# A change to a kernel

A Trainium2 kernel in Tile. Each change is traced through the code before it is run; then its result is given, and at the end why.

## The inputs

From the reference program:

~~~python
D_MODEL = 1024
BATCH = 1
SEQ = 512
DEPTH = 1
D_MIX = D_MODEL
HEAD_SIZE = 64
RWKV_DIM = D_MIX // 2
RWKV_HEADS = RWKV_DIM // HEAD_SIZE
POOL_DIM = D_MIX - RWKV_DIM
POOL_WINDOWS = (2, 4, 8, 16)
POOL_GROUPS = len(POOL_WINDOWS)
POOL_GROUP_DIM = POOL_DIM // POOL_GROUPS
DECAY_LORA = max(32, int(round(1.8 * D_MODEL ** 0.5 / 32)) * 32)
AAA_LORA = max(32, int(round(1.8 * D_MODEL ** 0.5 / 32)) * 32)
GATE_LORA = max(32, int(round(0.6 * D_MODEL ** 0.8 / 32)) * 32)
N_DIR = 2
RWKV_IN = 3 * RWKV_DIM + N_DIR * DECAY_LORA + N_DIR * AAA_LORA + GATE_LORA
D_IN = RWKV_IN + POOL_DIM
RWKV_SPLITS = (RWKV_DIM, 2 * RWKV_DIM, 3 * RWKV_DIM,
               3 * RWKV_DIM + N_DIR * DECAY_LORA,
               3 * RWKV_DIM + N_DIR * DECAY_LORA + N_DIR * AAA_LORA)
GN_EPS = 64e-5
RMS_EPS = 1e-5
N_KEYS = 128
N_EXPERTS = N_KEYS * N_KEYS
PEER_HEADS = 8
PEER_TOPK = 16
PEER_QDIM = 256
PEER_KHALF = PEER_QDIM // 2
PEER_BLOCK = 128
DEPTH_2 = 2
CHUNK = 64
def setup_inputs(seed=0):
    out = dict(first_inputs(seed))
    for name, value in second_inputs(seed + 1).items():
        if name != "x":
            out[name + "_2"] = value
    return out
def setup_inputs(seed=0):
    import zlib
    import numpy as np
    out = dict(_drawn_inputs(seed))
    spreads = {}
    factors = {'mem_norm_2': 8.0,
     'gla_gate_b_2': 3.506,
     'gla_out_norm_2': 13.565,
     'mem_qk_norm_2': 8.0,
     'conv_b_2': 2.848}
    for name, (base, spread) in spreads.items():
        noise = np.random.default_rng([zlib.crc32(name.encode()), seed]).standard_normal(out[name].shape)
        drawn = base * np.exp(spread * noise) if base else spread * noise
        out[name] = __import__('jax').numpy.asarray(drawn.astype(out[name].dtype))
    for name, factor in factors.items():
        out[name] = (out[name] * factor).astype(out[name].dtype)
    return out
~~~

## The kernel

This version passes the check below. Parts that the changes do not touch are left out, as marked.

~~~python
from contextlib import ExitStack
import math
import numpy as np
import concourse.bass as bass
import concourse.tile as tile
from concourse import mybir
F32 = mybir.dt.float32
F32R = mybir.dt.float32r
BF16 = mybir.dt.bfloat16
U32 = mybir.dt.uint32
AF = mybir.ActivationFunctionType
ALU = mybir.AluOpType
AX = mybir.AxisListType
PSUM = bass.MemoryType.PSUM
D = 1024
S = 512
NT = 4
KD = D // 128
CE = math.exp(-0.5)
def _cols(w, blocks):
    k = w.shape[0] // 128
# ... lines 22 to 27 left out
class Pack:
    def __init__(self):
        self.parts, self.at, self.n = [], {}, 0
    def add(self, name, v):
# ... lines 32 to 35 left out
        self.parts.append(a.reshape(c, 128).T)
        self.at[name] = self.n
# ... lines 38 to 40 left out
def layout1(i):
    f = np.float32
    o = {}
    o["x"] = i["x"].reshape(S, D)
# ... lines 45 to 47 left out
    pk.add("mu0", mu[0])
    pk.add("mu1", mu[1])
# ... lines 50 to 53 left out
    pk.add("k_a", i["k_a"][0])
# ... lines 55 to 58 left out
    o["pv1"] = pk.array()
# ... lines 60 to 86 left out
    rc = np.zeros((128, 4, S), f)
    for g, w in enumerate((2, 4, 8, 16)):
        cnt = np.clip(t + w // 2, 0, S) - np.clip(t - w // 2, 0, S)
        rc[:, g] = (1.0 / cnt).astype(f)
    c["rc"] = rc.reshape(128, 4 * S)
    at, n, parts = {}, 0, []
    for k, v in c.items():
        at[k] = (n, v.shape[1])
        n += v.shape[1]
        parts.append(v)
    o["cst1"] = np.concatenate(parts, axis=1)
    return o, {"pv1": pk.at, "cst1": at}
class Ctx:
    pass
def mm3(nc, out, l, r, start, stop):
    nc.tensor.matmul(out=out, lhsT=l[0], rhs=r[0], start=start, stop=False)
    nc.tensor.matmul(out=out, lhsT=l[0], rhs=r[1], start=False, stop=False)
    nc.tensor.matmul(out=out, lhsT=l[1], rhs=r[0], start=False, stop=stop)
def split(nc, hi, lo, src, eng=None):
    nc.scalar.activation(out=hi, in_=src, func=AF.Copy)
    (eng or nc.vector).tensor_tensor(out=lo, in0=src, in1=hi.bitcast(F32), op=ALU.subtract)
def rsqrt(nc, pool, m):
    V = nc.vector
    r = pool.tile(list(m.shape), F32, name="rsq_r")
    t = pool.tile(list(m.shape), F32, name="rsq_t")
    nc.scalar.activation(out=r, in_=m, func=AF.Sqrt)
    V.reciprocal(out=r, in_=r)
    V.tensor_tensor(out=t, in0=m, in1=r, op=ALU.mult)
    V.scalar_tensor_tensor(out=t, in0=t, scalar=-0.5, in1=r, op0=ALU.mult, op1=ALU.mult)
    V.scalar_tensor_tensor(out=t, in0=t, scalar=1.5, in1=r, op0=ALU.add, op1=ALU.mult)
    return t
def norm_rows(g, x, wbc, eps, out, small):
# ... lines 119 to 122 left out
    nc.gpsimd.tensor_scalar(out=m, in0=ss, scalar1=1.0 / x.shape[-1], scalar2=eps, op0=ALU.mult, op1=ALU.add)
    r = small.tile([128, 1], F32, tag="rstd", name="rstd")
    nc.gpsimd.tensor_tensor(out=r, in0=m, in1=g.negh[:, 0:1], op=ALU.pow)
    nc.vector.scalar_tensor_tensor(out=out, in0=x, scalar=r, in1=wbc, op0=ALU.mult, op1=ALU.mult)
def transpose_split(g, xn, hT, tb, ps, tag):
    nc = g.nc
    for h in range(2):
        pt = ps.tile([128, 4, 128], F32, tag=tag, name="ptr")
        for q in range(4):
            nc.tensor.transpose(out=pt[:, q], in_=xn[:, (4 * h + q) * 128:(4 * h + q + 1) * 128], identity=g.ident)
        split(nc, hT[0][:, 4 * h:4 * h + 4, tb * 128:(tb + 1) * 128], hT[1][:, 4 * h:4 * h + 4, tb * 128:(tb + 1) * 128], pt)
def norm_hT(g, w_row, eps, hT, ps, tag, src=None, side="left", tiles=range(4)):
    nc, tc = g.nc, g.tc
# ... lines 136 to 149 stand in the diff
def load_split(g, pool, src, shape, tag, eng=None, rawtag="raw", dma=None):
    nc = g.nc
    raw = pool.tile(shape, F32, tag=rawtag, name="raw")
    (dma or nc.sync).dma_start(out=raw, in_=src)
    hi = pool.tile(shape, F32R, tag=tag + "h", name=tag + "h")
    lo = pool.tile(shape, F32R, tag=tag + "l", name=tag + "l")
    split(nc, hi, lo, raw, eng)
    return hi, lo
def setup(g, I):
    nc = g.nc
    g.negh = g.cpool.tile([128, 8], F32, name="negh")
    nc.vector.memset(g.negh, -0.5)
    g.ident = g.cpool.tile([128, 128], F32, name="ident")
    a, n = g.at["cst1"]["ident"]
    nc.sync.dma_start(out=g.ident, in_=I["cst1"][:, a:a + n])
def scratch(g, dp):
    g.vnat = dp.tile([2, S, 512], F32, name="vnat")
    g.vts = dp.tile([4, 128, S], F32, name="vts")
    g.spill = dp.tile([2, 2, 2, 128, 1024], F32, name="spill")
    g.rkk = dp.tile([4, 128, 3, S], F32, name="rkk")
    g.yg = dp.tile([4, 4, 128, S], F32, name="yg")
    g.scr = dp.tile([2, 3, 2, 2, 8, 4160], F32, name="scr")
def mixer(g, I):
    nc, tc = g.nc, g.tc
    V, A, G = nc.vector, nc.scalar, nc.gpsimd
    es = ExitStack()
# ... lines 176 to 209 stand in the diff
        w.ps = es.enter_context(tc.tile_pool(name="w_ps", bufs=2, space=PSUM))
        w.pi = es.enter_context(tc.tile_pool(name="w_pi", bufs=2, space=PSUM))
        w.pr = es.enter_context(tc.tile_pool(name="w_pr", bufs=1, space=PSUM))
        mid = es.enter_context(ExitStack())
# ... lines 214 to 220 stand in the diff
            w.e = tmp.enter_context(tc.tile_pool(name="w_e", bufs=1, reuse_waits="tile"))
            w.msc = const(kp, "msc", [128, 128])
            w.mlv = const(kp, "mlv", [128, 2, 64])
            w.bo = const(kp, "bo", [128, 128])
            w.lora = []
            for nm in ("w_up_l", "a_up_l"):
                t = kp.tile([128, 512], F32, name=nm)
# ... lines 228 to 253 stand in the diff
                            if b:
                                kt, kk = (w.e.tile([128, 2, S], F32, tag=n, name="kt") for n in ("sg", "kd"))
                            else:
                                kt, kk = (w.e.tile([128, 2, S], F32, tag=n, name="kt") for n in ("BK0", "BK1"))
                        if b < 4:
                            dst = kt[:, b % 2]
                        elif b >= 14:
                            dst = tp.tile([128, 528], F32, tag=("pp", "rc")[b - 14], name="gd")[:m, 0:S]
                        else:
                            dst = tp.tile([128, S], F32, tag="sh", name="sh", bufs=2)
                        q, cc = slice(0, m), n0 // 128
                        A.activation(out=dst, in_=p[:m], func=AF.Copy, scale=c0[q, cc:cc + 1])
                        V.scalar_tensor_tensor(out=dst[:, 1:], in0=p[:m, :S - 1], scalar=col("mu0", cc, q), in1=dst[:, 1:],
                                               op0=ALU.mult, op1=ALU.add)
                        V.scalar_tensor_tensor(out=dst[:, :S - 1], in0=p[:m, 1:], scalar=col("mu1", cc, q),
# ... lines 269 to 275 left out
                        if b in (4, 5):
                            f, t = (AF.Tanh, w.wdT) if b == 4 else (AF.Copy, w.adT)
                            A.activation(out=t[0:64], in_=dst[0:64], func=f)
                            A.activation(out=t[64:128, ::-1], in_=dst[64:128], func=f)
                        if b >= 14:
                            A.activation(out=dst, in_=dst, func=AF.Tanh, scale=0.5)
                            G.tensor_scalar(out=dst, in0=dst, scalar1=0.5, scalar2=0.5, op0=ALU.mult, op1=ALU.add)
                            gd.append(dst)
                        if 10 <= b < 14:
# ... lines 285 to 288 left out
                            for d, src in ((0, dst), (1, vr)):
                                pt = w.pr.tile([128, 4, 128], F32, tag="r", name="ptr")
                                for c in range(4):
                                    nc.tensor.transpose(out=pt[:, c], in_=src[:, c * 128:(c + 1) * 128], identity=g.ident)
# ... lines 293 to 295 left out
                    else:
# ... lines 297 to 310 left out
                        rc = tp.tile([128, 528], F32, tag="rc", name="rc")[:, 0:S]
                        a, _ = ca["rc"]
                        nc.sync.dma_start(out=rc, in_=I["cst1"][:, a + i * S:a + (i + 1) * S])
                        pw = tp.tile([128, 128], F32, tag="pw", name="pw")
                        nc.sync.dma_start(out=pw, in_=I["pool_w_l"][:, i * 128:(i + 1) * 128])
                        V.tensor_tensor(out=rc, in0=cur[:, 8:8 + S], in1=rc, op=ALU.mult)
                        V.tensor_tensor(out=rc, in0=rc, in1=pp[:, 8:8 + S], op=ALU.subtract)
                        p2 = pm.tile([128, S], F32, tag="mm", name="pmm")
                        nc.tensor.matmul(out=p2, lhsT=pw, rhs=rc, start=True, stop=True)
                        yf = tp.tile([128, S], F32, tag="sh", name="yf", bufs=2)
                        A.activation(out=yf, in_=p2, func=AF.Copy, scale=col("psc", i))
# ... lines 322 to 326 left out
                    if b == TERMS_AT[1]:
                        Ps.append(wkv_terms(g, w, 1))
# ... lines 329 to 354 left out
        for j in range(4):
            if j == 3:
# ... lines 357 to 360 left out
                def out_terms(half, ks, first, last, tbs=range(NT)):
                    for k in ks:
                        wo = load_w(g, op, I["w_out_l"][k * 128:(k + 1) * 128, half * 512:(half + 1) * 512], 512, k % 2)
                        for tb in tbs:
                            t = slice(tb * 128, (tb + 1) * 128)
                            mm3(nc, acc[half, tb], (ys[k][0][:, t], ys[k][1][:, t]), wo, first and k == ks[0], last and k == ks[-1])
                ys = {}
            wkv_chain(g, w, Ps[j])
            if j < 2:
                Ps.append(wkv_load(g, w, j + 2, w.p if j else p2, aR))
# ... lines 371 to 381 left out
        for tb in range(NT):
            acc[0, tb] = (w.ps, w.pi)[tb // 2].tile([128, S], F32, tag="pi"[tb // 2], name="acc")
        out_terms(0, early, True, False)
        for tb in range(3):
# ... lines 386 to 391 left out
        wo = [load_w(g, op, I["w_out_l"][384:512, half * 512:(half + 1) * 512], 512, half) for half in range(2)]
        for tb in range(NT):
            for half in range(2):
                t = slice(tb * 128, (tb + 1) * 128)
                mm3(nc, acc[half, tb], (ys[3][0][:, t], ys[3][1][:, t]), wo[half], False, True)
        res.close()
        xp = g.es.enter_context(tc.tile_pool(name="xp", bufs=1, **rt))
        g.x = xp.tile([128, NT, D], F32, name="x")
        g.hT = tuple(xp.tile([128, KD, S], F32R, name=f"hT{q}") for q in "hl")
        for tb in range(NT):
            nc.sync.dma_start(out=g.x[:, tb], in_=I["x"][tb * 128:(tb + 1) * 128, :])
            for half in range(2):
                xs = g.x[:, tb, half * 512:(half + 1) * 512]
                V.tensor_tensor(out=xs, in0=acc[half, tb], in1=xs, op=ALU.add)
def chunks(ap):
    return ap.rearrange("p (c t) -> p c t", c=8)
def rsqrt_wide(g, m, r, t):
    nc = g.nc
    nc.scalar.activation(out=r, in_=m, func=AF.Abs_reciprocal_sqrt)
    nc.vector.tensor_tensor(out=t, in0=m, in1=r, op=ALU.mult)
    nc.vector.scalar_tensor_tensor(out=t, in0=t, scalar=-0.5, in1=r, op0=ALU.mult, op1=ALU.mult)
    nc.vector.scalar_tensor_tensor(out=r, in0=t, scalar=1.5, in1=r, op0=ALU.add, op1=ALU.mult)
# ... lines 414 to 419 stand in the diff
    V, A = nc.vector, nc.scalar
    m = w.e.tile([128, 2, S], F32, tag="u", name="m")
    for jj in range(2):
        j = 2 * h + jj
        V.tensor_scalar(out=kk[:, jj], in0=kt[:, jj], scalar1=w.col("k_k", j), scalar2=None, op0=ALU.mult)
        sq = w.e.tile([128, S], F32, tag="u2", name="sq")
        A.activation(out=sq, in_=kk[:, jj], func=AF.Square)
        p = w.ps.tile([128, S], F32, tag="p", name="p")
        nc.tensor.matmul(out=p, lhsT=w.bo, rhs=sq, start=True, stop=True)
        V.tensor_scalar(out=m[:, jj], in0=p, scalar1=1e-24, scalar2=None, op0=ALU.max)
    r = w.e.tile([128, 2, S], F32, tag="y0", name="r")
    t = w.e.tile([128, 2, S], F32, tag="W", name="t")
    rsqrt_wide(g, m, r, t)
    V.tensor_tensor(out=kk, in0=kk, in1=r, op=ALU.mult)
# ... lines 434 to 450 left out
def wkv_terms(g, w, j, spill=None):
    nc = g.nc
    V, A, G = nc.vector, nc.scalar, nc.gpsimd
    tp, ps, col = w.e, w.ps, w.col
    P = None if spill is not None else wkv_set(g, w, j, w.p, w.a, tp)
# ... lines 456 to 459 left out
    rev = (slice(None), slice(None, None, -1))
    r, k, kk = ([rk[:, q][:, rev[d]] for d in range(2)] for q in range(3))
    for d in range(2):
        rows = slice(64 * d, 64 * d + 64)
        for t, lo, x in ((sg, 0, w.wdT), (a, 1, w.adT)):
            p = ps.tile([128, S], F32, tag="p", name="p")
            nc.tensor.matmul(out=p, lhsT=w.lora[lo][rows, j * 128:(j + 1) * 128], rhs=x[rows], start=True, stop=True)
            A.activation(out=t[:, d], in_=p, func=AF.Tanh, scale=0.5, bias=w.half[:, 8 * lo + 4 * d + j:8 * lo + 4 * d + j + 1])
        V.tensor_scalar(out=sg[:, d], in0=sg[:, d], scalar1=0.5, scalar2=0.5, op0=ALU.mult, op1=ALU.add)
# ... lines 469 to 473 left out
    for d in range(2):
        y, v = y0[:, d], u[:, d]
        V.scalar_tensor_tensor(out=v, in0=y, scalar=1.0, in1=v, op0=ALU.add, op1=ALU.mult)
        V.scalar_tensor_tensor(out=v, in0=v, scalar=-1.0, in1=y, op0=ALU.add, op1=ALU.add)
        V.scalar_tensor_tensor(out=v, in0=y, scalar=1.0, in1=v, op0=ALU.add, op1=ALU.mult)
        V.scalar_tensor_tensor(out=y, in0=v, scalar=-0.5, in1=y, op0=ALU.mult, op1=ALU.add)
        V.tensor_tensor_scan(out=v, data0=w.oz, data1=sg[:, d], initial=0.0, op0=ALU.mult, op1=ALU.add)
        G.tensor_copy(out=w.w1[:, d, ::64], in_=y0[:, d, ::64])
        G.memset(y0[:, d, ::64], 0.0)
        V.tensor_tensor_scan(out=W[:, d], data0=y, data1=w.w1[:, d], initial=0.0, op0=ALU.mult, op1=ALU.add)
    A.activation(out=u, in_=u, func=AF.Exp, scale=CE)
    A.activation(out=a, in_=a, func=AF.Identity, scale=0.5, bias=w.half[:, 16:17])
    kd, bT = sg, a
    for d in range(2):
        A.activation(out=kd[:, d], in_=a[:, d], func=AF.Identity, scale=col("k_a", j), bias=w.oka[:, j:j + 1])
        G.tensor_tensor(out=kd[:, d], in0=k[d], in1=kd[:, d], op=ALU.mult)
        G.tensor_tensor(out=bT[:, d], in0=kk[d], in1=a[:, d], op=ALU.mult)
    for d in range(2):
        V.tensor_tensor(out=y0[:, d], in0=W[:, d], in1=u[:, d], op=ALU.mult)
        V.scalar_tensor_tensor(out=y0[:, d], in0=y0[:, d], scalar=2.0, in1=u[:, d], op0=ALU.subtract, op1=ALU.mult, reverse0=True)
    G.tensor_copy(out=w.WC[j], in_=W[:, :, 63::64])
    for d in range(2):
# ... lines 496 to 498 left out
        V.scalar_tensor_tensor(out=AR[:, :, 1:64], in0=k3[:, :, 1:], scalar=-1.0, in1=W3[:, :, 0:63], op0=ALU.mult, op1=ALU.mult)
        V.tensor_scalar(out=AR[:, :, 0], in0=k3[:, :, 0], scalar1=-1.0, scalar2=None, op0=ALU.mult)
        for e in range(2):
            q = slice(64 * e, 64 * e + 64)
            V.tensor_tensor(out=BK[q, :, e], in0=b3[q], in1=y3[q], op=ALU.mult)
            (G if e else V).tensor_tensor(out=BK[q, :, 1 - e], in0=kd3[q], in1=y3[q], op=ALU.mult)
        (G if d else V).tensor_tensor(out=AR[:, :, 64:128], in0=chunks(r[d]), in1=W3, op=ALU.mult)
# ... lines 506 to 509 left out
    G.tensor_tensor(out=s, in0=kd[:, 0], in1=kd[:, 1, ::-1], op=ALU.add)
    V.scalar_tensor_tensor(out=s, in0=r[0], scalar=col("r_k", j), in1=s, op0=ALU.mult, op1=ALU.mult)
# ... lines 512 to 516 left out
def wkv_scores(g, w, P):
    nc = g.nc
    V, A = nc.vector, nc.scalar
    for d in range(2):
        for c in (0, 4):
            for e in range(2):
                q = slice(64 * e, 64 * e + 64)
# ... lines 524 to 527 left out
                V.tensor_tensor(out=P.sc[:, d, c:c + 4, e], in0=p, in1=w.msc[:, None, :].to_broadcast([128, 4, 128]), op=ALU.mult)
# ... lines 529 to 533 left out
def wkv_inverse(g, w, P):
    nc = g.nc
    V, A, G = nc.vector, nc.scalar, nc.gpsimd
    ps, ip, mp = w.pi, w.i, w.m
    E = [slice(0, 64), slice(64, 128)]
    ls, ts, tts = (g.scr[P.j % 2, q] for q in range(3))
    full = lambda scr, d, e: scr[d, e, :, 0:4096].rearrange("c (s t) -> s c t", s=64)
    diag = lambda scr: scr.rearrange("d e c x -> (d e c x)").rearrange("(p x) -> p x", p=128)[:, 0:1024].rearrange(
        "p (s t) -> p s t", t=64)[:, :, 0:16]
    for d in range(2):
        for e, q in enumerate(E):
# ... lines 545 to 551 left out
    for t in range(1, 16):
        V.tensor_tensor(out=pr[:, 0:t, 0:t], in0=X[:, 0:t, t:t + 1].rearrange("p s o -> p o s").to_broadcast([128, t, t]),
                        in1=Tb[:, 0:t, 0:t].rearrange("p s c -> p c s"), op=ALU.mult)
        V.tensor_reduce(out=Tb[:, t, 0:t], in_=pr[:, 0:t, 0:t], axis=AX.X, op=ALU.add)
    Tt = ip.tile([128, 16, 16], F32, tag="Tt", name="Tt")
    G.tensor_copy(out=Tt, in_=Tb.rearrange("p s t -> p t s"))
    T0 = ip.tile([128, 2, 8, 64], F32, tag="T0", name="T0")
    TT = P.TT
    for src, dr, dst in ((Tb, ts, T0), (Tt, tts, TT)):
        nc.sync.dma_start(out=diag(dr), in_=src)
        for d in range(2):
            for e, q in enumerate(E):
# ... lines 564 to 570 left out
    for lv in range(2):
        for d in range(2):
            C = mp.tile([128, 8, 64], F32, tag="C", name="C")
            for e, q in enumerate(E):
                (V if e else G).tensor_tensor(out=C[q], in0=P.sc[q, d, :, e, 0:64], in1=w.mlv[q, lv:lv + 1, :].to_broadcast([64, 8, 64]), op=ALU.mult)
            if lv == 1:
                for e, q in enumerate(E):
# ... lines 578 to 587 left out
def wkv_chain(g, w, P):
    nc = g.nc
    V, A, G = nc.vector, nc.scalar, nc.gpsimd
    pc, j = w.pc, P.j
    E = [slice(0, 64), slice(64, 128)]
# ... lines 593 to 598 left out
    for i in range(8):
# ... lines 600 to 613 left out
        for e, q in enumerate(E):
# ... lines 615 to 620 left out
        for e, q in enumerate(E):
            for d in range(2):
                nc.tensor.matmul(out=po[q, d, i % 4], lhsT=z[q, e, d], rhs=P.AR[d][q, i, 64:128], start=(i % 4 == 0 and d == 0), stop=False)
            if i < 7:
                sw = w.y.tile([128, 2, 64], F32, tag=f"sw{e}", name="sw")
                G.tensor_tensor(out=sw[q], in0=z[q, e], in1=P.WC[q, :, i:i + 1].to_broadcast([64, 2, 64]), op=ALU.mult)
                nxt[e].append(sw)
        for e, q in enumerate(E):
# ... lines 629 to 635 left out
        if i < 7:
            for e, q in enumerate(E):
# ... lines 638 to 640 left out
                if n is not None:
                    carry(n[q, e], e, nxt, i)
        for e, q in enumerate(E):
# ... lines 644 to 654 left out
def wkv_out(g, w, P):
    nc = g.nc
    V, A, G = nc.vector, nc.scalar, nc.gpsimd
    ps, tp, j, o = w.pr, w.g, P.j, P.oT
# ... lines 659 to 664 left out
    G.tensor_tensor(out=bn, in0=bn, in1=vt, op=ALU.mult)
    p = ps.tile([128, S], F32, tag="r", name="p")
    nc.tensor.matmul(out=p, lhsT=w.bo, rhs=o, start=True, stop=True)
    V.scalar_tensor_tensor(out=o, in0=p, scalar=-1.0 / 64, in1=o, op0=ALU.mult, op1=ALU.add)
# ... lines 669 to 672 left out
    V.tensor_scalar(out=m, in0=p, scalar1=1.0 / 64, scalar2=64e-5, op0=ALU.mult, op1=ALU.add)
# ... lines 674 to 676 left out
    V.tensor_tensor(out=r, in0=o, in1=r, op=ALU.mult)
    A.activation(out=r, in_=r, func=AF.Identity, scale=w.col("lnw", j), bias=w.col("lnb", j))
    V.tensor_tensor(out=r, in0=r, in1=bn, op=ALU.add)
    V.tensor_tensor(out=r, in0=r, in1=gt, op=ALU.mult)
# ... lines 681 to 691 left out
EARLY = 38
def layout2(i):
# ... lines 694 to 707 left out
    at, n, parts = {}, 0, []
    for k, v in c.items():
        at[k] = (n, v.shape[1])
        n += v.shape[1]
        parts.append(v)
    o["cst2"] = np.concatenate(parts, axis=1)
    return o, {"cst2": at}
def topk16(V, vals, idx, src, tmp):
    V.max(out=vals[:, 0:8], in_=src)
    V.max_index(out=idx[:, 0:8], in_max=vals[:, 0:8], in_values=src)
    V.match_replace(out=tmp, in_to_replace=vals[:, 0:8], in_values=src, imm_value=-3.0e38)
    V.max(out=vals[:, 8:16], in_=tmp)
    V.max_index(out=idx[:, 8:16], in_max=vals[:, 8:16], in_values=tmp)
def peer(g, I):
    nc, tc = g.nc, g.tc
    V, A, G = nc.vector, nc.scalar, nc.gpsimd
    es = ExitStack()
    with es:
        hp = es.enter_context(tc.tile_pool(name="p_h", bufs=1))
        hT = g.hT
        h3 = hp.tile([128, D], F32, name="h3")
# ... lines 729 to 731 left out
        up = es.enter_context(tc.tile_pool(name="p_u", bufs=2))
        wes = ExitStack()
        kp = wes.enter_context(tc.tile_pool(name="p_k", bufs=1))
        gateT = kp.tile([128, S], F32, name="gateT")
        i1s = kp.tile([128, S], F32, name="i1s")
        i2s = kp.tile([128, S], F32, name="i2s")
        iota = kp.tile([128, 128], F32, name="iota")
        G.iota(iota, pattern=[[1, 128]], base=0, channel_multiplier=0, allow_small_or_imprecise_dtypes=True)
        with tc.tile_pool(name="p_q", bufs=1) as qp:
            vals = qp.tile([128, NT, 16, 16], F32, name="vals")
            idx = qp.tile([128, NT, 16, 16], U32, name="idx")
            with tc.tile_pool(name="p_n", bufs=2) as np_, tc.tile_pool(name="p_n1", bufs=1) as n1, \
                    tc.tile_pool(name="p_ns", bufs=4) as small, \
                    tc.tile_pool(name="p_w", bufs=3) as wp, tc.tile_pool(name="p_ps", bufs=2, space=PSUM) as ps:
                wbc = n1.tile([128, D], F32, name="wbc")
# ... lines 747 to 749 left out
                for tb in range(NT):
                    xn = h3 if tb == 3 else np_.tile([128, D], F32, tag="xn", name="xn")
                    norm_rows(g, g.x[:, tb], wbc, 1e-5, xn, small)
                    transpose_split(g, xn, hT, tb, ps, "tr")
                for b in range(16):
                    hi, lo = load_split(g, wp, I["wq_l"][:, b * 1024:(b + 1) * 1024], [128, 1024], "wq", G)
                    p = ps.tile([128, S], F32, tag="mm", name="pmm")
                    for k in range(KD):
                        mm3(nc, p, (hi[:, k * 128:(k + 1) * 128], lo[:, k * 128:(k + 1) * 128]), (hT[0][:, k], hT[1][:, k]),
                            k == 0, k == KD - 1)
# ... lines 760 to 771 left out
            def first(j):
                hi, lo = load_split(g, up, I["u_l"][j], [128, 1024], "u", G if j < EARLY else V)
                p = sp_.tile([128, 512], F32, tag="S", name="S")[:, 0:TD]
                for k in range(KD):
                    mm3(nc, p, (hi[:, k * 128:(k + 1) * 128], lo[:, k * 128:(k + 1) * 128]), (hT[0][:, k, 0:TD], hT[1][:, k, 0:TD]),
                        k == 0, k == KD - 1)
                    if k < KD - 1:
# ... lines 779 to 792 left out
            with tc.tile_pool(name="p_t", bufs=2) as tp, tc.tile_pool(name="p_t1", bufs=1) as t1, \
                    tc.tile_pool(name="p_tp", bufs=2, space=PSUM) as ps, tc.tile_pool(name="p_ta", bufs=1, space=PSUM) as pa:
# ... lines 795 to 803 left out
                for tb in range(NT):
# ... lines 805 to 807 left out
                    for a, n in ((0, 16), (1, 8), (2, 5), (3, 4), (4, 3)):
                        o = TOPK_OFF[a]
                        G.tensor_tensor(out=cand[:, :, o:o + n], in0=v2[:, :, 0:n], in1=v1[:, :, a:a + 1].to_broadcast([128, 8, n]), op=ALU.add)
                    for a in (5, 6, 7):
                        o = TOPK_OFF[a]
                        G.tensor_tensor(out=cand[:, :, o:o + 2], in0=v2[:, :, 0:2], in1=v1[:, :, a:a + 1].to_broadcast([128, 8, 2]), op=ALU.add)
                    G.tensor_tensor(out=cand[:, :, 42:50], in0=v1[:, :, 8:16], in1=v2[:, :, 0:1].to_broadcast([128, 8, 8]), op=ALU.add)
# ... lines 815 to 820 left out
                    V.tensor_tensor(out=ga, in0=sc, in1=sc[:, :, 0:1].to_broadcast([128, 8, 16]), op=ALU.subtract)
# ... lines 822 to 825 left out
                    V.tensor_tensor(out=ga, in0=ga, in1=sm[:, :, None].to_broadcast([128, 8, 16]), op=ALU.mult)
# ... lines 827 to 835 left out
                    ts = slice(tb * 128, (tb + 1) * 128)
                    for q, dst in enumerate((posT, i1T, i2T, gateT)):
# ... lines 838 to 852 left out
                for s_, (src, dst) in enumerate(((i1T, i1s), (i2T, i2s))):
                    acc = pa.tile([128, S], F32, tag=f"acc{s_}", name=f"acc{s_}")
                    mks = []
                    for q in range(18):
                        if q < 16:
                            pb = ps.tile([128, S], F32, tag="pb", name="pb")
                            nc.tensor.matmul(out=pb, lhsT=bcq[:, q], rhs=src, start=True, stop=True)
                            mk = tp.tile([128, S], BF16, tag="mk", name="mk", bufs=4)
                            V.scalar_tensor_tensor(out=mk, in0=ab[:, s_], scalar=float(q), in1=pb, op0=ALU.is_equal, op1=ALU.mult)
                            mks.append(mk)
# ... lines 863 to 871 left out
        with tc.tile_pool(name="p_r", bufs=3) as rp, tc.tile_pool(name="p_st", bufs=2) as stp, \
                tc.tile_pool(name="p_rp", bufs=3, space=PSUM) as ps:
# ... lines 874 to 897 left out
        rows = es.enter_context(tc.tile_pool(name="p_rows", bufs=3, **pk))
# ... lines 899 to 902 left out
        out3 = one.tile([128, D], F32, name="out3")
# ... lines 904 to 970 left out
        with tc.tile_pool(name="p_fs", bufs=4) as small:
            wbc = rows.tile([128, D], F32, tag="r", name="wbc")
            nc.sync.dma_start(out=wbc, in_=I["nw"][2:3, :].partition_broadcast(128))
            for tb in (3, 0, 1, 2):
                src = out3
                if tb < 3:
                    src = rows.tile([128, D], F32, tag="r", name="src")
# ... lines 978 to 988 left out
def layout3(i):
    f = np.float32
    o, at = {}, {}
# ... lines 992 to 1027 left out
def setup3(g, I):
    nc = g.nc
    nv = I["pv3"].shape[1]
# ... lines 1031 to 1033 left out
def setup4(g, I):
    nc = g.nc
    V, A = nc.vector, nc.scalar
    lam_init = 0.8 - 0.6 * math.exp(-0.3 * 0)
    g.nlam = g.cpool.tile([128, 1], F32, name="nlam")
    with g.tc.tile_pool(name="lam", bufs=1) as tp:
# ... lines 1040 to 1042 left out
        V.tensor_tensor(out=lp, in0=lv[:, 0:4:2], in1=lv[:, 1:4:2], op=ALU.mult)
        le = tp.tile([128, 2], F32, name="le")
        V.tensor_reduce(out=le, in_=lp, axis=AX.X, op=ALU.add)
        A.activation(out=le, in_=le, func=AF.Exp)
        V.tensor_tensor(out=g.nlam, in0=le[:, 1:2], in1=le[:, 0:1], op=ALU.subtract)
        V.tensor_scalar(out=g.nlam, in0=g.nlam, scalar1=-lam_init, scalar2=None, op0=ALU.add)
    g.don = g.cpool.tile([128, 1], F32, name="don")
    V.tensor_scalar(out=g.don, in0=g.c3("don"), scalar1=1.0 - lam_init, scalar2=None, op0=ALU.mult)
    g.dq = g.cpool.tile([128, 1], F32, name="dq")
    V.tensor_scalar(out=g.dq, in0=g.c3("dqk0"), scalar1=0.125, scalar2=None, op0=ALU.mult)
    g.mqg = [g.cpool.tile([128, 1], F32, name=f"mqg{l}") for l in range(2)]
    for l in range(2):
        V.tensor_scalar(out=g.mqg[l], in0=g.c3(f"mqk{l}0"), scalar1=0.125, scalar2=None, op0=ALU.mult)
def head_rstd(g, small, rs, sq, n, w, eps):
# ... lines 1057 to 1059 left out
    nc.gpsimd.tensor_tensor(out=rs, in0=rs, in1=g.negh[:, 0:1].to_broadcast([128, n]), op=ALU.pow)
def load_w(g, wp, src, n, pool):
    nc = g.nc
    raw = wp.tile([128, n], F32, tag="raw", name="raw", bufs=3)
    nc.sync.dma_start(out=raw, in_=src)
    hi = wp.tile([128, n], F32R, tag="wh", name="wh")
    lo = wp.tile([128, n], F32R, tag="wl", name="wl")
    split(nc, hi, lo, raw, nc.gpsimd if pool else None)
    return hi, lo
def project(g, wT, hT, width, wp, ps, evac, tiles=range(4)):
    nc = g.nc
    ws = [load_w(g, wp, wT[:, k * width:(k + 1) * width], width, k % 2) for k in range(KD)]
    for tb in tiles:
        p = ps.tile([128, width], F32, tag="pj", name="pj")
        t = slice(tb * 128, (tb + 1) * 128)
        for k in range(KD):
            mm3(nc, p, (hT[0][:, k, t], hT[1][:, k, t]), ws[k], k == 0, k == KD - 1)
        evac(tb, p)
def layers_side(g, I, mT, up, gp, sp, small):
    nc = g.nc
    V, A, G = nc.vector, nc.scalar, nc.gpsimd
    psum = lambda shape: sp.tile(shape, F32, tag="S", name="pside")
# ... lines 1082 to 1089 left out
    nc.sync.dma_start(out=g.bscr, in_=bs[:, None, :].to_broadcast([6, 128, 640]))
    yield
    for l in range(2):
        wbc = up.tile([128, 1024], F32, tag="ul", name="mwbc")
        nc.sync.dma_start(out=wbc, in_=I["nw2"][3 * l + 2:3 * l + 3, :].partition_broadcast(128))
        for mt in range(2):
            xt = up.tile([128, 1024], F32, tag="raw", name="xin")
            nc.sync.dma_start(out=xt, in_=I["mem"][mt * 128:(mt + 1) * 128, :])
            xn = up.tile([128, 1024], F32, tag="uh", name="xn")
            norm_rows(g, xt, wbc, EPS2, xn, small)
# ... lines 1100 to 1106 left out
        for k in range(0, KD, 2):
            hi, lo = load_split(g, up, I[f"w_kv{l}"][k * 128:(k + 2) * 128].rearrange("(b p) n -> p b n", p=128), [128, 2, 512], "u")
            for b in range(2):
                for mt in range(2):
                    t = slice(mt * 128, (mt + 1) * 128)
                    mm3(nc, acc[mt], (mT[0][:, k + b, t], mT[1][:, k + b, t]), (hi[:, b], lo[:, b]), k + b == 0, k + b == KD - 1)
            yield
        kn = []
        for mt in range(2):
# ... lines 1116 to 1122 left out
            V.tensor_tensor(out=heads(sq), in0=heads(acc[mt][:, 0:256]), in1=rs[:, :, None].to_broadcast([128, 4, 64]), op=ALU.mult)
            kn.append(sq)
# ... lines 1125 to 1134 left out
def mem_queries(g, l, tb, v, mqT, tp, small, ps, gs):
    nc = g.nc
    V, A, G = nc.vector, nc.scalar, nc.gpsimd
# ... lines 1138 to 1141 left out
    V.tensor_tensor(out=heads(sq), in0=heads(v), in1=rs[:, :, None].to_broadcast([128, 4, 64]), op=ALU.mult)
# ... lines 1143 to 1146 left out
def cross(g, l, qT, kz, vm, yT, tp, small, pool):
    nc = g.nc
    V, A, G = nc.vector, nc.scalar, nc.gpsimd
    for j in range(2):
        PT = [tp.tile([128, 2, S], F32, tag="big", name="PT") for e in range(2)]
        for tb in range(NT):
            t = slice(tb * 128, (tb + 1) * 128)
            p = [pool["lg"].tile([128, 256], F32, tag="lg", name="lgm") for e in range(2)]
            mx = small.tile([128, 2], F32, tag="mx2", name="mx2")
            for e in range(2):
                r = slice(64 * e, 64 * e + 64)
# ... lines 1158 to 1179 left out
OUT_COLS = (slice(0, 384), slice(384, 768), slice(768, 1024))
def out_part(g, yT, w, ks, wp, ps):
# ... lines 1182 to 1184 left out
    def part(tb, c):
        t = slice(tb * 128, (tb + 1) * 128)
        p = ps.tile([128, 384], F32, tag="pj", name="po")[:, 0:c.stop - c.start]
        for k in ks:
            mm3(nc, p, (yT[k][0][:, t], yT[k][1][:, t]), ws[k, c.start], k == ks[0], k == ks[-1])
        xs = g.x[:, tb, c]
        nc.vector.tensor_tensor(out=xs, in0=p, in1=xs, op=ALU.add)
# ... lines 1192 to 1198 left out
        for tb in range(NT):
# ... lines 1200 to 1202 left out
def layer(g, I, l):
    nc, tc = g.nc, g.tc
    V, A, G = nc.vector, nc.scalar, nc.gpsimd
    g.tiles = range(4) if l else (3, 0, 1, 2)
    with ExitStack() as es:
        pool_ = lambda n, b, **k: es.enter_context(tc.tile_pool(name=n, bufs=b, reuse_waits="tile", **k))
        hT = g.hT
        wp = pool_("l_w", LW, side="right")
        pool = {n: pool_("l_p" + n, b, space=PSUM) for n, b in (("lg", 2), ("pw", 1), ("po", 1), ("oT", 1), ("pt", 1), ("pj", 2))}
        norm_hT(g, I["nw2"][3 * l:3 * l + 1, :], EPS2, hT, pool["lg"], "lg", side="right", tiles=g.tiles)
# ... lines 1213 to 1217 left out
        tp = pool_("l_t", 2)
# ... lines 1219 to 1223 left out
        yT = {k: tuple(hT[q][:, k] for q in range(2)) if k in last else
              tuple(yp.tile([128, S], F32R, name=f"y{k}{q}") for q in range(2)) for k in range(8)}
        (gla if l else diff)(g, I, l, es, hT, yT, kz, vm, mqT, gs, wp, tp, small, pool)
    conv_ffn(g, I, l)
def diff(g, I, l, es, hT, yT, kz, vm, mqT, gs, wp, tp, small, pool):
    nc, tc = g.nc, g.tc
    V, A, G = nc.vector, nc.scalar, nc.gpsimd
    if True:
# ... lines 1232 to 1235 left out
        def proj(h):
            def evac(tb, p):
                t = slice(tb * 128, (tb + 1) * 128)
# ... lines 1239 to 1245 left out
                V.tensor_tensor(out=heads(sq), in0=heads(qk), in1=rs[:, :, None].to_broadcast([128, 4, 64]), op=ALU.mult)
# ... lines 1247 to 1251 left out
            o = KD * (256 + 384 * h)
            project(g, I["w_d_l"][:, o:o + KD * 384], hT, 384, wp, pool["pj"], evac, g.tiles)
        def attend(h):
            oT = pool["oT"].tile([128, S], F32, tag="oT", name="oT")
            for tb in range(NT):
                t = slice(tb * 128, (tb + 1) * 128)
# ... lines 1258 to 1261 left out
                for m in range(2):
                    r = slice(64 * m, 64 * m + 64)
# ... lines 1264 to 1297 left out
        project(g, I["w_d_l"][:, 0:KD * 256], hT, 256, wp, pool["pj"], mq, g.tiles)
# ... lines 1299 to 1312 left out
def gla(g, I, l, es, hT, yT, kz, vm, mqT, gs_, wp, tp, small, pool):
    nc, tc = g.nc, g.tc
    V, A, G = nc.vector, nc.scalar, nc.gpsimd
    if True:
        ap = es.enter_context(tc.tile_pool(name="g_a", bufs=1, reuse_waits="tile"))
        a0, n0 = g.at["cst1"]["rs"]
        rs_ = ap.tile([128, 512], F32, name="rs")
        nc.sync.dma_start(out=rs_, in_=I["cst1"][:, a0:a0 + n0])
# ... lines 1321 to 1350 left out
        def rproj(q):
# ... lines 1352 to 1354 left out
            o = KD * (272 + 384 * q)
            project(g, I["w_g_l"][:, o:o + KD * 384], hT, 384, wp, pool["pj"], evac, g.tiles)
        def proj(h):
# ... lines 1358 to 1366 left out
            o = KD * (272 + 768 + 384 * h)
            project(g, I["w_g_l"][:, o:o + KD * 384], hT, 384, wp, pool["pj"], evac, g.tiles)
        def attend(h):
# ... lines 1370 to 1378 left out
            V.tensor_tensor(out=chunks(kt), in0=c3[:, :, 63:64].to_broadcast([96, 8, 64]), in1=c3, op=ALU.subtract)
# ... lines 1380 to 1387 left out
            for tb in range(NT):
                t = slice(tb * 128, (tb + 1) * 128)
                nc.tensor.matmul(out=pf[:, tb], lhsT=ke[:, t], rhs=qi[:, t], start=True, stop=True)
            for e_ in range(2):
                r = slice(64 * e_, 64 * e_ + 64)
                A.activation(out=sc[r, :, r], in_=pf[r, :, r], func=AF.Copy)
            pp = pool["lg"].tile([128, 4, 128], F32, tag="lg", name="pp")
            for tb in range(NT):
                t = slice(tb * 128, (tb + 1) * 128)
# ... lines 1397 to 1404 left out
            for tb in range(NT):
                v = vN[:, tb, h]
                po = pool["po"].tile([128, 192], F32, tag="po", name="po")
                for e_ in range(2):
                    r = slice(64 * e_, 64 * e_ + 64)
# ... lines 1410 to 1432 left out
        project(g, I["w_g_l"][:, 0:KD * 272], hT, 272, wp, pool["pj"], mq, g.tiles)
# ... lines 1434 to 1436 left out
        for tb in range(NT):
            G.tensor_tensor(out=gs[:, tb], in0=gs[:, tb], in1=gon[:, None, :].to_broadcast([128, 4, 192]), op=ALU.mult)
# ... lines 1439 to 1462 left out
def conv_ffn(g, I, l):
    nc, tc = g.nc, g.tc
    V, A, G = nc.vector, nc.scalar, nc.gpsimd
    rt = dict(reuse_waits="tile")
    with ExitStack() as es:
        yp = es.enter_context(tc.tile_pool(name="f_y", bufs=1, **rt))
        yT = (yp.tile([128, NFF, S], F32R, name="fTh"), yp.tile([128, NFF, S], F32R, name="fTl"))
        hT = g.hT
        with tc.tile_pool(name="f_w", bufs=3, side="right", **rt) as wp, tc.tile_pool(name="f_t", bufs=2, side="right", **rt) as tp, \
                tc.tile_pool(name="f_tr", bufs=2, space=PSUM, **rt) as pt, tc.tile_pool(name="f_ps", bufs=4, space=PSUM, **rt) as ps:
            norm_hT(g, I["nw2"][3 * l + 1:3 * l + 2, :], EPS2, hT, pt, "tr")
            dp = es.enter_context(tc.tile_pool(name="f_d", bufs=DN_LAST, **rt))
            for b in range(NFF):
                ws, ups = [], []
                for q in range(2):
                    o = (2 * b + q) * 1024
                    ws.append(load_split(g, wp, I[f"w_up{l}"][:, o:o + 1024], [128, 1024], "wu", G if q else None))
                    ups.append(ps.tile([128, S], F32, tag="up", name="pu"))
                for t in (slice(0, 384), slice(384, 512)) if b == 0 else (slice(0, 512),):
                    for (hi, lo), p in zip(ws, ups):
                        for k in range(KD):
                            mm3(nc, p[:, t], (hi[:, k * 128:(k + 1) * 128], lo[:, k * 128:(k + 1) * 128]), (hT[0][:, k, t], hT[1][:, k, t]),
                                k == 0, k == KD - 1)
                cc = []
                for q, p in enumerate(ups):
# ... lines 1488 to 1492 left out
                    cc.append(c)
# ... lines 1494 to 1496 left out
        with tc.tile_pool(name="f_pd", bufs=1, space=PSUM, **rt) as ps:
            acc = [[ps.tile([128, 512], F32, name=f"dn{half}{tb}") for tb in range(NT)] for half in (1, 0)][::-1]
            for half in range(2):
                hs = slice(half * 512, (half + 1) * 512)
                ks = list(range(NFF))
                groups = [[k] for k in ks[:NFF - DN_LAST * half]] + ([ks[NFF - DN_LAST:]] if half else [])
                for gr in groups:
# ... lines 1504 to 1509 left out
                    for tb in range(NT):
                        t = slice(tb * 128, (tb + 1) * 128)
                        for k in gr:
                            mm3(nc, acc[half][tb], (yT[0][:, k, t], yT[1][:, k, t]), ws[k], k == 0, k == NFF - 1)
                for tb in range(NT):
                    xs = g.x[:, tb, hs]
                    V.tensor_tensor(out=xs, in0=acc[half][tb], in1=xs, op=ALU.add)
DN_LAST = 5
def layout(inputs):
    i = {k: np.asarray(v) for k, v in inputs.items()}
    arrays, at = {}, {}
    for f in (layout1, layout2, layout3):
        o, a = f(i)
        arrays.update(o)
        at.update(a)
    return {k: np.ascontiguousarray(v) for k, v in arrays.items()}, at
def build(nc, tc, I, out, at):
    g = Ctx()
    g.nc, g.tc, g.at = nc, tc, at
    with ExitStack() as es:
        g.es = es
        g.cpool = es.enter_context(tc.tile_pool(name="const", bufs=1))
        dp = es.enter_context(tc.tile_pool(name="dram", bufs=1, space=bass.MemoryType.DRAM))
        scratch(g, dp)
        g.wscr = dp.tile([TD // WCH, 128, 128, WCH], F32, name="wscr")
# ... lines 1535 to 1543 stand in the diff
            layer(g, I, l)
        for tb in range(NT):
            nc.sync.dma_start(out=out[tb * 128:(tb + 1) * 128, :], in_=g.x[:, tb])
def kernel(**inputs):
    import concourse.bacc as bacc
    from concourse.bass_utils import run_bass_kernel_spmd
    arrays, at = layout(inputs)
    nc = bacc.Bacc("TRN2", target_bir_lowering=False, num_devices=1)
    I = {k: nc.dram_tensor(f"in_{k}", v.shape, mybir.dt.from_np(v.dtype), kind="ExternalInput").ap() for k, v in arrays.items()}
    out = nc.dram_tensor("out", (S, D), F32, kind="ExternalOutput").ap()
    with tile.TileContext(nc, schedule_with_timeline_sim=True) as tc:
        build(nc, tc, I, out, at)
    r = run_bass_kernel_spmd(nc, [{f"in_{k}": v for k, v in arrays.items()}], core_ids=[0])
    return r.results[0]["out"].reshape(1, S, D)
~~~

## The check

Each version is built for the chip and then run in the instruction-level simulator with its race detector on. The run must end, and the outputs must be finite and agree with the reference within bounds. A version can fail by a data race, a semaphore race, a deadlock, NaN or inf, wrong values, a read of memory that it has not written, or a refusal by the build. The simulator fills memory that was never written with NaN and refuses most reads of bytes that still belong to an earlier tile. Tile gives a tile its slot at its first write; tiles of one tag take their slots in the order in which the code first writes them, while other ready work may be reordered; a deadlock over slots is found when the kernel is built.

## Change 1, to the kernel above

~~~diff
--- before.py
+++ after.py
@@ -136,14 +136,15 @@
     rt = dict(side=side, reuse_waits="tile")
     with tc.tile_pool(name="nrmw", bufs=1, **rt) as pw, tc.tile_pool(name="nrm", bufs=2, **rt) as p, \
             tc.tile_pool(name="nrms", bufs=4, **rt) as small:
+        xs = {}
+        if src is not None:
+            for tb in tiles:
+                xs[tb] = p.tile([128, D], F32, name=f"xin{tb}", bufs=1)
+                nc.sync.dma_start(out=xs[tb], in_=src[tb * 128:(tb + 1) * 128, :])
         wbc = pw.tile([128, D], F32, name="wbc")
         nc.sync.dma_start(out=wbc, in_=w_row.partition_broadcast(128))
         for tb in tiles:
-            if src is None:
-                xt = g.x[:, tb]
-            else:
-                xt = p.tile([128, D], F32, tag="xin", name="xin")
-                nc.sync.dma_start(out=xt, in_=src[tb * 128:(tb + 1) * 128, :])
+            xt = g.x[:, tb] if src is None else xs[tb]
             xn = p.tile([128, D], F32, tag="xn", name="xn")
             norm_rows(g, xt, wbc, eps, xn, small)
             transpose_split(g, xn, hT, tb, ps, tag)
@@ -176,34 +177,6 @@
     with es:
         w = Ctx()
         kp = es.enter_context(tc.tile_pool(name="m_keep", bufs=1))
-        nv = I["pv1"].shape[1]
-        pvt = kp.tile([128, nv], F32, name="pvt")
-        nc.sync.dma_start(out=pvt, in_=I["pv1"])
-        at, ca = g.at["pv1"], g.at["cst1"]
-        def col(name, j=0, rows=slice(0, 128)):
-            return pvt[rows, at[name] + j:at[name] + j + 1]
-        def const(pool, name, shape):
-            a, n = ca[name]
-            t = pool.tile([128, n], F32, name=name)
-            nc.sync.dma_start(out=t, in_=I["cst1"][:, a:a + n])
-            return t if len(shape) == 2 else t.rearrange("p (a b) -> p a b", a=shape[1])
-        w.col = col
-        c0 = kp.tile([128, 16], F32, name="c0")
-        V.tensor_tensor(out=c0, in0=pvt[:, at["mu0"]:at["mu0"] + 16], in1=pvt[:, at["mu1"]:at["mu1"] + 16], op=ALU.add)
-        V.tensor_scalar(out=c0, in0=c0, scalar1=-1.0, scalar2=1.0, op0=ALU.mult, op1=ALU.add)
-        w.oka = kp.tile([128, 4], F32, name="oka")
-        V.tensor_scalar(out=w.oka, in0=pvt[:, at["k_a"]:at["k_a"] + 4], scalar1=-1.0, scalar2=1.0, op0=ALU.mult, op1=ALU.add)
-        w.half = kp.tile([128, 17], F32, name="half")
-        for q, n in enumerate(("w00", "w01", "a00", "a01")):
-            V.tensor_scalar(out=w.half[:, 4 * q:4 * q + 4], in0=pvt[:, at[n]:at[n] + 4], scalar1=0.5, scalar2=None, op0=ALU.mult)
-        G.memset(w.half[:, 16:17], 0.5)
-        w.oz = kp.tile([128, S], BF16, name="oz")
-        G.memset(w.oz, 1.0)
-        G.memset(w.oz[:, ::64], 0.0)
-        w.wdT = kp.tile([128, S], F32, name="wdT")
-        w.adT = kp.tile([128, S], F32, name="adT")
-        w.w1 = kp.tile([128, 2, S], F32, name="w1")
-        G.memset(w.w1, 0.0)
         w.p = es.enter_context(tc.tile_pool(name="w_p", bufs=2))
         w.a = es.enter_context(tc.tile_pool(name="w_a", bufs=2))
         w.WC = [kp.tile([128, 2, 8], F32, name=f"WC{j}") for j in range(4)]
@@ -214,7 +187,36 @@
         with ExitStack() as tmp, tc.tile_pool(name="m_h", bufs=1, side="right") as hp, tc.tile_pool(name="m_w", bufs=WINB, side="right") as wp, \
                 tc.tile_pool(name="m_ps", bufs=3, space=PSUM) as pm:
             hT = (hp.tile([128, KD, S], F32R, name="hTh"), hp.tile([128, KD, S], F32R, name="hTl"))
+            setup(g, I)
             norm_hT(g, I["nw"][0:1, :], 1e-5, hT, w.ps, "p", src=I["x"])
+            nv = I["pv1"].shape[1]
+            pvt = kp.tile([128, nv], F32, name="pvt")
+            nc.sync.dma_start(out=pvt, in_=I["pv1"])
+            at, ca = g.at["pv1"], g.at["cst1"]
+            def col(name, j=0, rows=slice(0, 128)):
+                return pvt[rows, at[name] + j:at[name] + j + 1]
+            def const(pool, name, shape):
+                a, n = ca[name]
+                t = pool.tile([128, n], F32, name=name)
+                nc.sync.dma_start(out=t, in_=I["cst1"][:, a:a + n])
+                return t if len(shape) == 2 else t.rearrange("p (a b) -> p a b", a=shape[1])
+            w.col = col
+            c0 = kp.tile([128, 16], F32, name="c0")
+            V.tensor_tensor(out=c0, in0=pvt[:, at["mu0"]:at["mu0"] + 16], in1=pvt[:, at["mu1"]:at["mu1"] + 16], op=ALU.add)
+            V.tensor_scalar(out=c0, in0=c0, scalar1=-1.0, scalar2=1.0, op0=ALU.mult, op1=ALU.add)
+            w.oka = kp.tile([128, 4], F32, name="oka")
+            V.tensor_scalar(out=w.oka, in0=pvt[:, at["k_a"]:at["k_a"] + 4], scalar1=-1.0, scalar2=1.0, op0=ALU.mult, op1=ALU.add)
+            w.half = kp.tile([128, 17], F32, name="half")
+            for q, n in enumerate(("w00", "w01", "a00", "a01")):
+                V.tensor_scalar(out=w.half[:, 4 * q:4 * q + 4], in0=pvt[:, at[n]:at[n] + 4], scalar1=0.5, scalar2=None, op0=ALU.mult)
+            G.memset(w.half[:, 16:17], 0.5)
+            w.oz = kp.tile([128, S], BF16, name="oz")
+            G.memset(w.oz, 1.0)
+            G.memset(w.oz[:, ::64], 0.0)
+            w.wdT = kp.tile([128, S], F32, name="wdT")
+            w.adT = kp.tile([128, S], F32, name="adT")
+            w.w1 = kp.tile([128, 2, S], F32, name="w1")
+            G.memset(w.w1, 0.0)
             w.i = mid.enter_context(tc.tile_pool(name="w_i", bufs=1, reuse_waits="tile"))
             w.m = mid.enter_context(tc.tile_pool(name="w_m", bufs=2, reuse_waits="tile"))
             w.rk = tmp.enter_context(tc.tile_pool(name="w_rk", bufs=1, reuse_waits="tile"))
@@ -228,26 +230,30 @@
                 nc.sync.dma_start(out=t, in_=I[nm])
                 w.lora.append(t)
             with tc.tile_pool(name="m_t", bufs=1, side="right") as tp:
-                zt = tp.tile([128, 528], F32, tag="rc", name="zt")[:, 0:520]
-                G.memset(zt, 0.0)
-                for b in range(2):
-                    for q in (1, 2):
-                        z = g.scr[b, q].rearrange("d e c x -> (d e c x)").rearrange("(p y x) -> p y x", p=128, y=2)
-                        nc.sync.dma_start(out=z, in_=zt[:, None, :].to_broadcast([128, 2, 520]))
                 gd = []
                 for b in ORDER:
+                    if b == 2:
+                        zt = tp.tile([128, 528], F32, tag="rc", name="zt")[:, 0:520]
+                        G.memset(zt, 0.0)
+                        for e in range(2):
+                            for q in (1, 2):
+                                z = g.scr[e, q].rearrange("d e c x -> (d e c x)").rearrange("(p y x) -> p y x", p=128, y=2)
+                                nc.sync.dma_start(out=z, in_=zt[:, None, :].to_broadcast([128, 2, 520]))
                     n0, m = IN_BLOCKS[b]
                     o = 8 * sum(n for _, n in IN_BLOCKS[:b])
                     p = pm.tile([128, S], F32, tag="mm", name="pmm")
+                    wh = []
                     for half in range(2):
                         hi = wp.tile([128, 4 * m], F32R, tag="wih", name="wih")
                         lo = wp.tile([128, 4 * m], F32R, tag="wil", name="wil")
                         raw = wp.tile([128, 4 * m], F32, tag="wir", name="wir", bufs=RAWB)
                         nc.sync.dma_start(out=raw, in_=I["w_in_l"][:, o + half * 4 * m:o + (half + 1) * 4 * m])
                         split(nc, hi, lo, raw, G if b in ON_POOL else None)
-                        for k in range(4):
-                            kk_ = 4 * half + k
-                            mm3(nc, p[:m], (hi[:, k * m:(k + 1) * m], lo[:, k * m:(k + 1) * m]), (hT[0][:, kk_], hT[1][:, kk_]),
+                        wh.append((hi, lo))
+                    for t in (slice(0, 256), slice(256, 512)) if b in BY_HALVES else (slice(0, 512),):
+                        for kk_ in range(KD):
+                            (hi, lo), k = wh[kk_ // 4], kk_ % 4
+                            mm3(nc, p[:m, t], (hi[:, k * m:(k + 1) * m], lo[:, k * m:(k + 1) * m]), (hT[0][:, kk_, t], hT[1][:, kk_, t]),
                                 kk_ == 0, kk_ == KD - 1)
                     if b < 16:
                         if b in (0, 2):
@@ -414,6 +420,7 @@
 ORDER = list(range(20))
 TERMS_AT = (6, 9, 12, 15)
 ON_POOL = range(10)
+BY_HALVES = (0, 1)
 RAWB, WINB = 2, 3
 def wkv_keys(g, w, h, kt, kk):
     nc = g.nc
@@ -1535,9 +1542,8 @@
         g.bscr = dp.tile([6, 128, 640], F32, name="bscr")
         g.mk = dp.tile([2, 128, 2, 256], F32, name="mk")
         g.mv = dp.tile([2, 128, 2, 256], F32, name="mv")
-        setup(g, I)
+        mixer(g, I)
         setup3(g, I)
-        mixer(g, I)
         setup4(g, I)
         peer(g, I)
         for l in range(2):
~~~

### Trace

1. The hunks in order.
 - `norm_hT`: with `src` given, four tiles `xin0..xin3` (bufs=1) are loaded before `wbc`; the rotating `xin` tag goes.
 - `mixer` head: pvt, c0, oka, half, oz, wdT, adT, w1 and the helpers `col` and `const` move below `norm_hT`; `setup(g, I)` now runs just before it.
 - Zeroing of `g.scr` through `zt` (tag "rc") moves into the block loop at `b == 2`, with loop name `e`.
 - Input projection: both weight halves are collected in `wh`; blocks 0 and 1 run their matmuls over column halves of one PSUM tile.
 - New constant `BY_HALVES = (0, 1)`.
 - `build`: `mixer` comes before `setup3`, and `setup` leaves `build`.

2. `xs`, trips tb = 0, 1, 3. Tile `xin{tb}` is written by one `dma_start` and read by `norm_rows(g, xt, wbc, ...)` under `xs[tb]`. Do four tiles without a tag share one slot? They carry distinct names, as do the untagged `hT{q}` tiles of bufs=1, which must coexist. The names matter; `name=f"xin{tb}"` separates them. `tiles` is a range or a tuple, so iterating it twice is harmless. With `src=None` (the layers, conv_ffn) the dictionary stays empty and `xt = g.x[:, tb]`, as before.

3. Does the extra space fit? `xin` grows from 2 × 4096 to 4 × 4096 bytes per partition, an 8 KiB rise on the left side. The visible tiles of the norm pools are then wbc 4, xin 16 and xn 8, or 28 KiB, plus small ones. These pools close before w_i, w_m, w_rk and w_e open on that side. w_e alone carries tags sg, kd, BK0, BK1, u, y0 and W at [128, 2, 512] fp32, 4 KiB each: 28 KiB, plus u2 at 2 KiB; w_i, w_m and w_rk add more, and m_t stands on the right at the same time. hp and wp are open in both phases. The later phase therefore remains the larger one, and the rise does not set the peak. The full total cannot be formed because lines are left out.

4. `setup` and `setup3`. Who writes `g.negh` and `g.ident` before the first read? The first readers are `op=ALU.pow` in `norm_rows` and `identity=g.ident` in `transpose_split`, both inside `norm_hT`, and `setup(g, I)` stands one line above it. Between the mixer's start and that line only pools and tiles are created. The tiles go to `g.cpool`, opened first in `build`. Can that pool take tiles after inner pools have come and gone? `setup4` did so after `mixer` in the passing code with `g.nlam`, whose slots are bufs=1 and never rotated.
 Does the mixer need anything from `setup3`? The printed mixer lines use inputs such as pv1, cst1, nw and w_in_l, and scratch tensors; `g.c3` is printed only in setup4. Most of setup3's body is left out, as are some mixer lines. peer, which drives `layers_side`, still comes afterwards.

5. Moved constants. `pvt` is first read by `c0`'s add, after its own DMA. The first use of `c0` and `col` is the evacuation of block 0, in the loop below. `const` is first called at `w.msc = const(kp, "msc", ...)`, below its definition. `w.wdT` is written at b = 4 and read in `wkv_terms`, from b = 6 at the earliest. `w.oz`, `w.half` and `w.w1` are memset or computed before that too. The lines between old and new position (w.p, w.a, WC, PSUM pools, hT) read none of them. GpSimd now has these memsets after the norm's pow operations; their dependencies are tile accesses, which Tile synchronises, and no hand-written wait was removed with the block.

6. `zt` at b = 2. `ORDER = list(range(20))`, so the branch runs exactly once. The tag "rc" is otherwise written at b = 15 (`("pp", "rc")[b - 14]`) and at b ≥ 16, so first-write order is still zt, gd, rc. Is `g.scr` zeroed before `wkv_inverse` uses it? Its first call takes a `P` from `wkv_terms`, and `TERMS_AT` begins at 6, later than 2; the call line is not printed. The DRAM tile's writes precede in code, so the later `diag(dr)` store is ordered behind them by access history. The extent matches: 2·2·8·4160 = 133120 = 128·2·520. Renaming the loop variable to `e` keeps `b` intact for `IN_BLOCKS[b]`.

7. Weight slots. Tags wih and wil have WINB = 3 and raw has RAWB = 2. Block 0 takes slots 0 and 1; block 1's first half takes 2; its second half needs slot 0, freed when block 0's matmuls finish. Can this lock? Block 0's matmuls need only slots 0 and 1, hT and one of three pm banks, all from earlier code. At b = 19 the same rule holds: two live halves of three slots, always released by an earlier block. raw is released by its own `split`.

8. Column halves. For b = 0, `t = slice(0, 256)` runs kk_ = 0..7, three matmuls each, start at kk_ = 0 and stop at 7; then 256:512 repeats. `wh[kk_ // 4]` and `kk_ % 4` select the same weights as before. Does the second start spoil the first half? As the Trainium skill's PSUM page has it, a starting matmul clears the written-bits over the whole 2 KiB bank but not data. Columns 0:256 have already received their last addition, since TensorE matmuls complete in program order, and nothing adds there again. The second group sets bits only on its own columns, so later accumulations are right. One bank, no interleaved open groups.
 Could ScalarE read early? `in_=p[:m]` covers all 512 columns and so depends on both groups, and same-bank accesses by two engines are serialised.

9. Operand shapes: rhs `hT[0][:, kk_, t]` is [128, 256] F32R and the output `p[:m, t]` matches. Reads of hT columns 0:256 depend on the splits for tb 0 and 1. The name `t` shadows the lora tile, already appended to `w.lora`; the b = 4, 5 branch assigns its own `t`.

10. PSUM banks: 2 + 2 + 1 + 3 = 8, unchanged; norm's transposes still rotate through w.ps "p".

11. Weighing. No fault was found. The riskiest new access is the second `start` in a bank that holds a finished half; program order of the two groups and bit-only clearing close it. Remaining doubt lies in the hidden lines of `setup3` and in the space total. The forecast is a pass.

Verdict before the run: it passes the check (chance of passing: 90 in 100).

### Result

The version passed the check.

## Why change 1 passed

A near version produced NaN or inf:

~~~text
NonfiniteError: rkk_63 has 65536 nan elements, 33.33333333333333%
~~~

From that version to this one:

~~~diff
--- before.py
+++ after.py
@@ -236,7 +236,7 @@
                         zt = tp.tile([128, 528], F32, tag="rc", name="zt")[:, 0:520]
                         G.memset(zt, 0.0)
-                        for b in range(2):
+                        for e in range(2):
                             for q in (1, 2):
-                                z = g.scr[b, q].rearrange("d e c x -> (d e c x)").rearrange("(p y x) -> p y x", p=128, y=2)
+                                z = g.scr[e, q].rearrange("d e c x -> (d e c x)").rearrange("(p y x) -> p y x", p=128, y=2)
                                 nc.sync.dma_start(out=z, in_=zt[:, None, :].to_broadcast([128, 2, 520]))
                     n0, m = IN_BLOCKS[b]
~~~

The easiest place to break is the zeroing of `g.scr`, which now sits inside `for b in ORDER:` under `if b == 2:`. Its loop variable must not be `b`. Here it is `for e in range(2):`, so `n0, m = IN_BLOCKS[b]`, `o`, `if b in (0, 2)` and `dst = kt[:, b % 2]` still see 2. The rule is Python's, seen in the code: a for-loop assigns its variable in the enclosing scope and leaves the last value there.

In the near version `for b in range(2):` leaves `b` at 1. The pass meant for block 2 then reads block 1's weights, skips the new `kt, kk` pair and writes `kt[:, 1]` again; block 2 is never projected. The message counts 65536 NaN elements, a third of 196608 = 128 × 3 × 512. That is one of the three [128, 512] planes of one `g.rkk` slice. Likely that plane was never written, so it kept the NaN fill; which plane is not shown, since the lines that store to `rkk` are left out.

The column halves also hold: the second `start` clears written-bits, not data, in the bank (Trainium skill, PSUM), and columns 0:256 are finished by then.

On a chip. No chip run of this version is shown, and a pass in the simulator leaves that open.

The trace in hindsight. The forecast was right. Step 6 decided it: "Renaming the loop variable to `e` keeps `b` intact for `IN_BLOCKS[b]`" names the very line on which the near version fails, though it does not follow what a clobbered `b` would do. Steps 4 and 8 close the other two real risks, `g.negh` and `g.ident` before their first read, and two groups in one bank.

The counts stand: 133120 elements of scratch, an 8 KiB rise, 8 PSUM banks.

Step 3 could not form the space total, step 4 rested on left-out lines of `setup3` and the mixer, and step 6 on the unprinted call of `wkv_inverse`. The pass settles these for the build and the simulator.

To carry over. When a block with its own Python loop is moved into the body of another loop, check that its loop variable does not reuse the outer one's name, and follow every later use of that name in the same trip.
